# A change to a kernel

A Trainium2 kernel in Tile for eight cores. Each change is traced through the code before it is run; then its result is given, and at the end why.

## The inputs

From the reference program:

~~~python
D_MODEL = 1024
BATCH = 1
SEQ = 1024
DEPTH = 1
HEAD_DIM = 64
HEADS_PER_GROUP = 8
DILATED_GROUPS = ((128, 1), (512, 4), (2048, 16))
N_ATTN_HEADS = HEADS_PER_GROUP * len(DILATED_GROUPS)
ATTN_QKV_WIDTH = N_ATTN_HEADS * HEAD_DIM
ATTN_OUT_WIDTH = HEADS_PER_GROUP * HEAD_DIM
N_FOURIER_GROUPS = 4
FOURIER_GROUP_DIM = 128
FOURIER_WIDTH = N_FOURIER_GROUPS * FOURIER_GROUP_DIM
D_FF = 4 * D_MODEL
NUM_BUCKETS = 32
REL_MAX_DISTANCE = 1024
Q_OFF = 0
K_OFF = Q_OFF + ATTN_QKV_WIDTH
V_OFF = K_OFF + ATTN_QKV_WIDTH
F_OFF = V_OFF + ATTN_QKV_WIDTH
GA_OFF = F_OFF + FOURIER_WIDTH
GF_OFF = GA_OFF + D_MODEL
IN_WIDTH = GF_OFF + D_MODEL
DEEPNORM_ALPHA = (2 * DEPTH) ** 0.25
DEEPNORM_BETA = (8 * DEPTH) ** -0.25
LN_EPS = 1e-5
NEG_INF = -1e30
kernel_name = "hybrid_fourier_dilated_attn_encoder"
_drawn_inputs = setup_float32
def setup_float32(seed: int = 0) -> dict:
    key = jax.random.key(0)
    ks = jax.random.split(key, 16)
    f32 = jnp.float32
    nrm = lambda k, shape, scale: jax.random.normal(k, shape, f32) * scale
    return {
        "x": nrm(ks[0], (BATCH, SEQ, D_MODEL), 1.0),
        "rel_bias": nrm(ks[1], (NUM_BUCKETS, N_ATTN_HEADS), 0.1),
        "w_in": nrm(ks[2], (DEPTH, D_MODEL, IN_WIDTH), D_MODEL ** -0.5),
        "w_fourier_out": nrm(ks[3], (DEPTH, FOURIER_WIDTH, D_MODEL), DEEPNORM_BETA * FOURIER_WIDTH ** -0.5),
        "w_attn_out": nrm(ks[4], (DEPTH, ATTN_OUT_WIDTH, D_MODEL), DEEPNORM_BETA * ATTN_OUT_WIDTH ** -0.5),
        "w_out": nrm(ks[5], (DEPTH, D_MODEL, D_MODEL), DEEPNORM_BETA * D_MODEL ** -0.5),
        "ln1_g": 1.0 + nrm(ks[6], (DEPTH, D_MODEL), 0.02),
        "ln1_b": nrm(ks[7], (DEPTH, D_MODEL), 0.02),
        "w_up": nrm(ks[8], (DEPTH, D_MODEL, D_FF), D_MODEL ** -0.5),
        "b_up": nrm(ks[9], (DEPTH, D_FF), 0.02),
        "w_down": nrm(ks[10], (DEPTH, D_FF, D_MODEL), DEEPNORM_BETA * D_FF ** -0.5),
        "b_down": nrm(ks[11], (DEPTH, D_MODEL), 0.02),
        "ln2_g": 1.0 + nrm(ks[12], (DEPTH, D_MODEL), 0.02),
        "ln2_b": nrm(ks[13], (DEPTH, D_MODEL), 0.02),
    }
def setup_float32(seed=0):
    import zlib
    import numpy as np
    out = dict(_drawn_inputs(seed))
    spreads = {}
    factors = {'rel_bias': 8.0,
     'w_attn_out': 3.436,
     'ln1_b': 2.766,
     'b_up': 4.658,
     'b_down': 3.946,
     'ln2_g': 2.889,
     'ln2_b': 2.747}
    for name, (base, spread) in spreads.items():
        noise = np.random.default_rng([zlib.crc32(name.encode()), seed]).standard_normal(out[name].shape)
        drawn = base * np.exp(spread * noise) if base else spread * noise
        out[name] = __import__('jax').numpy.asarray(drawn.astype(out[name].dtype))
    for name, factor in factors.items():
        out[name] = (out[name] * factor).astype(out[name].dtype)
    return out
def setup_inputs():
    return {k: jnp.asarray(v).astype(jnp.bfloat16) for k, v in setup_float32(0).items()}
~~~

## The kernel

This version passes the check below. Lines that stand in the diff are not repeated here, as marked.

~~~python
import math
import numpy as np
import ml_dtypes
import concourse.bass as bass
from concourse import mybir
from concourse.masks import make_identity
BF = mybir.dt.bfloat16
F32 = mybir.dt.float32
ACT = mybir.ActivationFunctionType
OP = mybir.AluOpType
GROUPS = [list(range(8))]
ALPHA = 2.0 ** 0.25
EPS = 1e-5
NEG = -1e30
W = 384
CORES = ("core_a", "core_b", "hbm")
def input_shard_spec():
    return {
        "w_fourier_out": (None, None, CORES),
        "w_attn_out": (None, None, CORES),
        "w_up": (None, None, CORES),
        "b_up": (None, CORES),
        "w_down": (None, CORES, None),
    }
def _buckets(rel):
    n = np.abs(rel)
    n_f = np.maximum(n, 1).astype(np.float32)
    large = 8 + (np.log(n_f / 8) / math.log(1024 / 8) * 8).astype(np.int32)
    large = np.minimum(large, 15)
    return (np.where(rel > 0, 16, 0) + np.where(n < 8, n, large)).astype(np.int32)
def _bias_onehot():
    oh = np.zeros((33, 6, W), np.float32)
    for g, d in enumerate((1, 4, 16)):
        for rev in range(2):
            i = np.arange(W)
            rel = (192 - i) if rev else (i - 192)
            if g < 2:
                b, ok = _buckets(rel * d), np.abs(rel) <= 64
            else:
                b, ok = _buckets(rel // 2 * d), (rel % 2 == 0) & (np.abs(rel) <= 126)
            oh[b[ok], 2 * g + rev, i[ok]] = 1.0
# ... lines 42 to 55 stand in the diff
    t = np.stack([np.cos(a) / 32, np.sin(a) / 32], 0)
    return t.reshape(1024, 512).astype(ml_dtypes.bfloat16)
def _f32_consts():
    signs = ((1, 1, 1, 1), (1, -1, 1, -1), (1, 1, -1, -1), (1, -1, -1, 1))
    c = np.zeros((4, 128, 128), np.float32)
    for j, sg in enumerate(signs):
        for b in range(4):
            for b2 in range(4):
                for t in range(32):
                    c[j, 32 * b + t, 32 * b2 + t] = sg[b] / 4
    return np.ascontiguousarray(c.transpose(1, 0, 2)).reshape(128, 512)
def _red_onehot():
    c = np.zeros((128, 2, 32), np.float32)
    for s in range(2):
        for p in range(128):
            c[p, s, 16 * s + p % 16] = 1.0
    return c.reshape(128, 64).astype(ml_dtypes.bfloat16)
def _alt():
    r = np.where(np.arange(512) % 2 == 0, 1.0, -1.0) / 32
    return r.reshape(1, 512).astype(ml_dtypes.bfloat16)
def _weave(a, b):
    n, m = len(a), len(b)
    j = 0
    for i, f in enumerate(a):
        f()
        while j < m and (j + 1) * n <= (i + 1) * m:
            b[j]()
            j += 1
# ... lines 84 to 90 stand in the diff
    out = outs[0]
    pid = nc.sync.partition_id()
    oh_d = nc.inline_tensor(_bias_onehot(), name="oh_d")
    cd_d = nc.inline_tensor(_chan_dft(), name="cd_d")
    sd_d = nc.inline_tensor(_seq_dft(), name="sd_d")
# ... lines 96 to 101 stand in the diff
        tc.psum_pool(name="ps", bufs=1) as ps,
        tc.tile_pool(name="dr", bufs=1, space=bass.MemoryType.DRAM) as dr,
        nc.allow_non_contiguous_dma(reason="small strided loads"),
        nc.allow_low_precision(reason="bf16 max"),
    ):
        def mm_tile(dt=F32, n=512):
            return ps.tile([128, n], dt, name="mm", tag="mm", bufs=3)
        def s_tile():
            return ps.tile([128, 512], F32, name="s", tag="s", bufs=3)
        def acc_tile():
# ... lines 112 to 122 stand in the diff
            out=tab[0:32],
            in_=ins["rel_bias"].rearrange("b (g h) -> b g h", h=8)[:, :, bass.ds(pid, 1)].rearrange("b g o -> b (g o)"),
# ... lines 125 to 149 stand in the diff
        K = sb.tile([65, 3, 1024], BF, name="K")
        nc.gpsimd.memset(K[64:65], 1.0)
        mhalf = sb.tile([128, 2], F32, name="mhalf")
        nc.gpsimd.memset(mhalf[:], -0.5)
        svs = [sb.tile([128, 2, 8], F32, name=f"sv{i}") for i in range(6)]
        for sv in svs:
# ... lines 156 to 163 stand in the diff
        nc.sync.dma_start(out=alc[:], in_=al_d[0:1, 0:128].rearrange("o p -> p o"))
        wg = sb.tile([128, 8, 2, 128], BF, name="wg")
        for i in range(2):
            nc.sync.dma_start(out=wg[:, :, i, :], in_=w_in[:, :, 5120 + 1024 * i:6144 + 1024 * i][:, :, bass.ds(pid * 128, 128)])
        sd = sb.tile([128, 2, 4, 512], BF, name="sd", tag="sdd")
# ... lines 169 to 175 stand in the diff
        for h in range(2):
            for c in range(4):
                nc.sync.dma_start(
                    out=xr[32 * c:32 * c + 32, h],
                    in_=ins["x"][0, 512 * h:512 * h + 512, 256 * c:256 * c + 256][bass.ds(pid * 64, 64), :].rearrange("(q t) f -> t q f", q=2))
        gb = sb.tile([128, 5, 256], BF, name="gb")
        for i, nm in enumerate(("ln1_g", "ln1_b", "b_down", "ln2_g", "ln2_b")):
            for c in range(4):
                nc.sync.dma_start(out=gb[32 * c:32 * c + 32, i, :], in_=ins[nm][0:1, 256 * c:256 * c + 256].to_broadcast([32, 256]))
        bu16 = sb.tile([128, 4], BF, name="bu16")
        nc.sync.dma_start(out=bu16[:], in_=ins["b_up"][0].rearrange("(m p) -> p m", p=128))
        fc = sb.tile([128, 512], F32, name="fc")
        nc.sync.dma_start(out=fc[:], in_=fc_d[:, :])
        ro = sb.tile([128, 2, 32], BF, name="ro")
        nc.sync.dma_start(out=ro[:].rearrange("p s t -> p (s t)"), in_=ro_d[:, :])
        wu = sb.tile([128, 8, 512], BF, name="wu")
# ... lines 192 to 231 stand in the diff
                return t[:, 128 * i:128 * i + 128]
            if g == 1:
                s = 512 * (i // 4) + i % 4
                return t[:, s:s + 509:4]
            return t[:, i:i + 1017:8]
        mall = sb.tile([128, 24], F32, name="mall")
        def first_pass(g, i, dst):
            if g == 0:
                lo, hi = max(0, 128 * i - 64), min(1024, 128 * i + 192)
                kk, b0 = K[0:64, 0, lo:hi], lo - (128 * i - 64)
                bias = BT[:, 0, b0:b0 + hi - lo]
                n = hi - lo
            elif g == 1:
                h, r = divmod(i, 4)
                kk = K[0:64, 1, r + 4 * 64 * h:r + 4 * (64 * h + 191) + 1:4]
                bias = BT[:, 2, 64 - 64 * h:256 - 64 * h]
                n = 192
            else:
                kk = toks(K[0:64, 2, :], 2, i)
# ... lines 251 to 264 stand in the diff
            def mm(i, k):
                nc.tensor.matmul(p[:, 64 * i:64 * i + 64], toks(xT[:, k, :], g, i), wv[:, k, g, :], start=k == 0, stop=k == 7, skip_group_check=True)
                if i == 7 and k == 7:
                    nc.scalar.copy(V[:, g, :, 0:64], p[:].rearrange("p (i c) -> p i c", i=8))
            return [lambda i=i, k=k: mm(i, k) for i in range(8) for k in range(8)]
        def run(*lists):
# ... lines 271 to 294 stand in the diff
                nc.tensor.matmul(p[:], wg[:, k, i, :], xT[:, k, 512 * h:512 * h + 512], start=k == 0, stop=k == 7)
# ... lines 296 to 315 stand in the diff
            nc.vector.tensor_tensor(
# ... lines 317 to 330 stand in the diff
            nc.tensor.matmul(pz[:, 256 + 64 * t:320 + 64 * t], uo[:, 128 * t:128 * t + 128], cd[:, 64:128], start=True, stop=True, skip_group_check=True)
        pz1 = sm_tile([1, 64])
        nc.tensor.matmul(pz1[:], u_sb[:, 512:513], cd[:, 0:64], start=True, stop=True)
        zc = sb.tile([128, 4, 64], BF, name="zc")
        zs = sb.tile([128, 4, 64], BF, name="zs")
        zn = sb.tile([128, 4, 64], BF, name="zn")
# ... lines 337 to 345 stand in the diff
            nc.tensor.matmul(pf[0][64:128, :], zc[:, t, :], sd[:, 0, t, :], start=t == 0, stop=False, skip_group_check=True)
            nc.tensor.matmul(pf[1][0:64, :], zc[:, t, :], sd[:, 0, t, :], start=t == 0, stop=False, skip_group_check=True)
        for t in range(4):
            nc.tensor.matmul(pf[0][64:128, :], zn[:, t, :], sd[:, 1, t, :], start=False, stop=False, skip_group_check=True)
            nc.tensor.matmul(pf[1][0:64, :], zs[:, t, :], sd[:, 1, t, :], start=False, stop=False, skip_group_check=True)
        nc.tensor.matmul(pf[0][64:128, :], z1[:], al[:], start=False, stop=True, skip_group_check=True)
        nc.tensor.matmul(pf[1][0:64, :], z1[:], al[:], start=False, stop=True, skip_group_check=True)
        pe = sm_tile([64, 1])
        for t in range(4):
            nc.tensor.matmul(pe[:], zc[:, t, :], alc[:], start=t == 0, stop=False)
        nc.tensor.matmul(pe[:], z1[:], al[:, 0:1], start=False, stop=True)
# ... lines 357 to 362 stand in the diff
                lo, hi = max(512 * h, 128 * j - 64), min(512 * h + 512, 128 * j + 192)
                if lo < hi:
                    b0 = lo - (128 * j - 64)
                    r.append((0, j, hi - lo, BT[:, 1, b0:b0 + hi - lo], (lo, 1)))
            for rr in range(4):
                for kt in range(2):
                    lo, hi = max(128 * h, 128 * kt - 64), min(128 * h + 128, 128 * kt + 192)
                    b0 = lo - (128 * kt - 64)
                    r.append((1, kt * 4 + rr, hi - lo, BT[:, 3, b0:b0 + hi - lo], (rr + 4 * lo, 4)))
            for i in range(8):
                r.append((2, i, 64, BT[:, 5, 64 + 64 * h:128 + 64 * h], (512 * h + i, 8)))
            return r
        def view(t, start, step, n):
            return t[:, start:start + step * (n - 1) + 1:step] if step > 1 else t[:, start:start + n]
        def pack(regs):
            banks, cur, used = [], [], 0
            for r in regs:
                if used + r[2] > 512 or (cur and cur[0][0][0] != r[0]):
                    banks.append((cur, used))
                    cur, used = [], 0
                cur.append((r, used))
# ... lines 384 to 390 stand in the diff
            def scores(bi):
                regs, used = banks[bi]
                st = s_tile()
                for (g, kt, n, bias, (s0, sp)), o in regs:
                    nc.tensor.matmul(st[:, o:o + n], ident[:], bias, start=True, stop=False, skip_group_check=True)
                    nc.tensor.matmul(st[:, o:o + n], toks(K[0:65, g, :], g, kt), view(Q[0:65, g, :], s0, sp, n), start=False, stop=True, skip_group_check=True)
                pt = wk.tile([128, 512], BF, name="pt", tag="pt", bufs=3)
                nc.scalar.activation(pt[:, 0:used], st[:, 0:used], ACT.Exp, scale=0.125)
                pts.append(pt)
            def values(bi):
                regs, used = banks[bi]
                for ri, ((g, kt, n, bias, (s0, sp)), o) in enumerate(regs):
                    nc.tensor.matmul(
                        view(acc[:], s0 - 512 * h, sp, n), V[:, g, kt, :], pts[bi][:, o:o + n],
                        start=bi == 0 and ri == 0, stop=bi == len(banks) - 1 and ri == len(regs) - 1, skip_group_check=True)
            nb = len(banks)
            for b in range(nb + 2):
                if b < nb:
# ... lines 409 to 422 stand in the diff
            for r in range(8):
                nc.tensor.matmul(ya[:], wy[0:64, r, :], big[0:64, r, c], start=r == 0, stop=r == 7)
                nc.tensor.matmul(yf[:], wy[64:128, r, :], big[64:128, r, c], start=r == 0, stop=r == 7)
            m1 = wk.tile([128, 512], BF, name="m1", tag="m1", bufs=1)
            m2 = wk.tile([128, 512], BF, name="m2", tag="m2", bufs=1)
            mg = sb.tile([128, 512], BF, name=f"mg{h}")
            nc.vector.scalar_tensor_tensor(m1[:], tgs[h, 0][:], 1.0, ya[:], OP.add, OP.mult)
# ... lines 430 to 445 stand in the diff
            for q in range(nq):
# ... lines 447 to 455 stand in the diff
            for q in range(nq):
                nc.vector.scalar_tensor_tensor(dst[:, q, :], t[:, q, :], rstd[:, q:q + 1], gb[:, gi + 1, :], OP.mult, OP.add)
        hss = [sb.tile([128, 2, 256], BF, name=f"hs{h}") for h in range(2)]
        hls = [sb.tile([128, 8, 64], BF, name=f"hl{h}") for h in range(2)]
        hbs = [sb.tile([128, 2, 256], F32, name=f"hb{h}") for h in range(2)]
        def out_proj(h):
            po = acc_tile()
            for q in range(2):
                for r in range(8):
                    for c in range(4):
                        nc.tensor.matmul(
                            po[32 * c:32 * c + 32, 256 * q:256 * q + 256], mTs[h][:, r, 32 * q:32 * q + 32], wo[:, r, 256 * c:256 * c + 256],
                            start=r == 0, stop=r == 7, skip_group_check=True)
# ... lines 469 to 476 stand in the diff
                for c in range(2):
                    j = 2 * q + c
                    nc.tensor.transpose(pt[:, j * 128:(j + 1) * 128], hss[h][:, q, c * 128:(c + 1) * 128], ident[:])
            for q in range(2):
                dst = hls[h][:, :, 32 * q:32 * q + 32].rearrange("p (b c) t -> p c b t", c=2)
                src = pt[:, 256 * q:256 * q + 256].rearrange("p (c b t) -> p c b t", c=2, b=4)
                if q:
# ... lines 484 to 517 stand in the diff
        os_ = sb.tile([128, 4, 256], BF, name="os_")
        h1s = [sb.tile([128, 4, 512], BF, name=f"h1{h}", tag="wqh", bufs=2) for h in range(2)]
        def mlp_up(h, m):
            p = mm_tile()
            for k in range(8):
                nc.tensor.matmul(p[:].rearrange("p (r t) -> p r t", r=8), wu[:, k, m * 128:(m + 1) * 128], hTs[h][:, :, k * 64:(k + 1) * 64], start=k == 0, stop=k == 7)
            a = wk.tile([128, 512], BF, name="a", tag="a")
            nc.scalar.activation(a[:].rearrange("p (s r t) -> p r s t", s=4, r=8), p[:].rearrange("p (r s t) -> p r s t", r=8, s=4), ACT.Relu, bias=bu[:, m:m + 1])
            nc.vector.tensor_tensor(h1s[h][:, m, :], a[:], a[:], OP.mult)
        def mlp_down(cc, h, s):
            d = dd[:, s, :]
            for c in range(2):
                p = mm_tile()
                for m in range(4):
                    nc.tensor.matmul(p[:], h1s[h][:, m, 128 * s:128 * s + 128], wd[:, m, 512 * c:512 * c + 512], start=m == 0, stop=m == 3)
                if c:
                    nc.vector.tensor_copy(d[:, 512:1024], p[:])
                else:
                    nc.scalar.copy(d[:, 0:512], p[:])
            i = 4 * h + s
            inc = cc.remote_dma_broadcast_einops(e_all[:, i, :], d, remote_sem=cc.sems[i], rearrange="R (S t) f -> S (R t) f", sizes={"t": 16})
            cc.wait_inc(cc.sems[i], inc, acquire=[e_all[:, i, :]])
        def reduce(pr, h, s):
            for c in range(4):
# ... lines 542 to 583 stand in the diff
~~~

## The check

Each version is built for the chip and then run in the instruction-level simulator with its race detector on. The run must end, and the outputs must be finite and agree with the reference within bounds. A version can fail by a data race, a semaphore race, a deadlock, NaN or inf, wrong values, a read of memory that it has not written, or a refusal by the build. The simulator fills memory that was never written with NaN and refuses most reads of bytes that still belong to an earlier tile. Tile gives a tile its slot at its first write; tiles of one tag take their slots in the order in which the code first writes them, while other ready work may be reordered; a deadlock over slots is found when the kernel is built. The race detector takes semaphore waits and drains, with what follows from them, as order. Queue order serves between TensorE's matmuls and transposes, except in the row-tile case below; on another engine it does not order a compute instruction's write after an earlier compute instruction's read, whatever the distance. It also counts as data races, when nothing orders them, two engines on one PSUM bank and 32-partition quadrant, reads included; two matmuls from different row tiles of one tiling mode into one bank and quadrant; and two Pool instructions in which different Q7 cores both read or both write the same 16 partitions, the cores being counted from each operand's start partition. A wait on an engine's compute instruction covers its earlier compute instructions. Most reads of SBUF or PSUM bytes last written under another tensor's name are refused, padding included.

## Change 1, to the kernel above

~~~diff
--- before.py
+++ after.py
@@ -42,14 +42,18 @@
             oh[32, 2 * g + rev, i[~ok]] = NEG
     return oh.reshape(33, 6 * W).astype(ml_dtypes.bfloat16)
 def _chan_dft():
-    ch = np.arange(128)[:, None]
-    t = np.zeros((8, 128, 128), np.float64)
+    ch = np.arange(64)[:, None]
+    t = np.zeros((8, 64, 128), np.float64)
     for c in range(8):
-        j = 64 * (c % 2) + np.arange(64)[None, :]
+        j = 2 * np.arange(64)[None, :] + c % 2
         a = 2 * np.pi * ((ch * j) % 128) / 128
         t[c, :, 0:64] = np.cos(a) / math.sqrt(128)
         t[c, :, 64:128] = np.sin(a) / math.sqrt(128)
-    return t.reshape(8 * 128, 128).astype(ml_dtypes.bfloat16)
+    return t.reshape(8 * 64, 128).astype(ml_dtypes.bfloat16)
+def _fold_sign():
+    s = np.ones((8, 128), np.float32)
+    s[1::2] = -1.0
+    return s.reshape(1024, 1)
 def _seq_dft():
     s = np.arange(512)
     a = 2 * np.pi * ((s[:, None] * s[None, :]) % 1024) / 1024
@@ -84,7 +88,7 @@
     for f in b[j:]:
         f()
 def kernel(tc, ins, outs):
-    with tc.manual_schedule(engines={mybir.EngineType.PE}):
+    with tc.manual_schedule(engines={mybir.EngineType.PE, mybir.EngineType.Activation, mybir.EngineType.DVE, mybir.EngineType.Pool}):
         _kernel(tc, ins, outs)
 def _kernel(tc, ins, outs):
     nc = tc.nc
@@ -96,6 +100,7 @@
     fc_d = nc.inline_tensor(_f32_consts(), name="fc_d")
     ro_d = nc.inline_tensor(_red_onehot(), name="ro_d")
     al_d = nc.inline_tensor(_alt(), name="al_d")
+    sg_d = nc.inline_tensor(_fold_sign(), name="sg_d")
     with (
         tc.sbuf_pool(name="sb", bufs=1) as sb,
         tc.sbuf_pool(name="wk", bufs=2) as wk,
@@ -112,11 +117,16 @@
             return ps.tile([128, 512], F32, name="acc", tag="acc", bufs=1)
         def sm_tile(shape, dt=F32):
             return ps.tile(shape, dt, name="sm", tag="sm", bufs=1)
-        wz = sb.tile([128, 128], BF, name="wz")
+        wz = sb.tile([128, 512], BF, name="wz")
         nc.vector.memset(wz[:], 0.0)
-        pw = s_tile()
-        for i in range(40):
-            nc.tensor.matmul(pw[:, 0:128], wz[:], wz[:], start=True, stop=True, skip_group_check=True)
+        def warm(n, w):
+            pw = s_tile()
+            for i in range(n):
+                nc.tensor.matmul(pw[:, 0:w], wz[:, 0:128], wz[:, 0:w], start=True, stop=True, skip_group_check=True)
+        warm(24, 128)
+        w_in = ins["w_in"][0].rearrange("(k p) c -> p k c", p=128)
+        xk = sb.tile([128, 8, 128], BF, name="xk")
+        nc.sync.dma_start(out=xk[:], in_=ins["x"][0].rearrange("(t p) d -> p t d", p=128)[:, :, bass.ds(pid * 128, 128)])
         tab = sb.tile([33, 3], BF, name="tab")
         nc.vector.memset(tab[32:33], 1.0)
         nc.sync.dma_start(
@@ -125,25 +135,37 @@
         )
         oh = sb.tile([33, 6 * W], BF, name="oh", tag="early2")
         nc.scalar.dma_start(out=oh[:], in_=oh_d[:, :])
-        x_all = sb.tile([128, 8, 1024], BF, name="x_all", tag="big")
         wq = sb.tile([128, 8, 3, 128], BF, name="wq", tag="wqh", bufs=2)
         wv = sb.tile([128, 8, 3, 64], BF, name="wv", tag="wqh", bufs=2)
-        w_in = ins["w_in"][0].rearrange("(k p) c -> p k c", p=128)
-        xin = ins["x"][0].rearrange("(t p) d -> t p d", p=128)
         def head_cols(sec, g):
             o = 1536 * sec + 512 * g
             return w_in[:, :, o:o + 512][:, :, bass.ds(pid * 64, 64)]
-        for t in range(4):
-            nc.sync.dma_start(out=x_all[:, t, :], in_=xin[t])
         for g in range(3):
             for c in range(2):
                 nc.sync.dma_start(out=wq[:, :, g, 64 * c:64 * c + 64], in_=head_cols(c, g))
-        for t in range(4, 8):
-            nc.sync.dma_start(out=x_all[:, t, :], in_=xin[t])
         for g in range(3):
             nc.sync.dma_start(out=wv[:, :, g, :], in_=head_cols(2, g))
         ident = sb.tile([128, 128], BF, name="ident")
         make_identity(nc, ident[:])
+        xm = sb.tile([128, 1024], BF, name="xm")
+        xT = sb.tile([128, 8, 1024], BF, name="xT", tag="xt")
+        big = sb.tile([128, 8, 1024], BF, name="bigr", tag="big")
+        mTs = [sb.tile([128, 8, 64], BF, name=f"mTall{h}") for h in range(2)]
+        hTs = [sb.tile([128, 8, 512], BF, name=f"hT{h}") for h in range(2)]
+        cm = tc.collective(replica_groups=GROUPS, shared_outs=[xT[:], big[:], mTs[0][:], mTs[1][:], hTs[0][:]], sems=9)
+        cc = cm.__enter__()
+        def send(i, dst, src, cc=cc, **kw):
+            inc = cc.remote_dma_broadcast_einops(dst, src, remote_sem=cc.sems[i], **kw)
+            cc.wait_inc(cc.sems[i], inc, acquire=[dst])
+        ag = dict(repeat="R p f -> S p R f")
+        px = mm_tile(BF, 1024)
+        for t in range(8):
+            nc.tensor.transpose(px[:, t * 128:(t + 1) * 128], xk[:, t, :], ident[:])
+        nc.vector.tensor_copy(xm[:, 0:256], px[:, 0:256])
+        nc.scalar.copy(xm[:, 256:512], px[:, 256:512])
+        nc.vector.tensor_copy(xm[:, 512:1024], px[:, 512:1024])
+        for i, (a, b) in enumerate(((0, 256), (256, 512), (512, 1024))):
+            send(i, xT[:, :, a:b], xm[:, a:b], **ag)
         V = sb.tile([128, 3, 8, 128], BF, name="V")
         nc.gpsimd.memset(V[:, :, :, 64:128], 1.0)
         Q = sb.tile([65, 3, 1024], BF, name="Q")
@@ -156,8 +178,10 @@
             nc.gpsimd.memset(sv[:], math.sqrt(EPS))
         wf = sb.tile([128, 8, 128], BF, name="wf")
         nc.sync.dma_start(out=wf[:], in_=w_in[:, :, 4608:5120][:, :, bass.ds((pid // 2) * 128, 128)])
-        cd = sb.tile([128, 128], BF, name="cd")
-        nc.sync.dma_start(out=cd[:], in_=cd_d[bass.ds(pid * 128, 128), :])
+        sg = sb.tile([128, 1], F32, name="sg")
+        nc.sync.dma_start(out=sg[:], in_=sg_d[bass.ds(pid * 128, 128), :])
+        cd = sb.tile([64, 128], BF, name="cd")
+        nc.sync.dma_start(out=cd[:], in_=cd_d[bass.ds(pid * 64, 64), :])
         al = sb.tile([1, 512], BF, name="al")
         nc.sync.dma_start(out=al[:], in_=al_d[:, :])
         alc = sb.tile([128, 1], BF, name="alc")
@@ -169,7 +193,9 @@
         nc.sync.dma_start(out=sd[:].rearrange("p f t s -> p (f t) s"), in_=sd_d[:, :].rearrange("(f t p) s -> p (f t) s", f=2, p=128))
         wy = sb.tile([128, 8, 128], BF, name="wy")
         nc.sync.dma_start(out=wy[0:64], in_=ins["w_attn_out"][0].rearrange("(r e) c -> e r c", e=64))
-        nc.sync.dma_start(out=wy[64:128], in_=ins["w_fourier_out"][0].rearrange("(r e) c -> e r c", e=64))
+        for i in range(2):
+            nc.sync.dma_start(
+                out=wy[64:128, i:8:2, :], in_=ins["w_fourier_out"][0].rearrange("(g m p) c -> m p g c", g=4, p=2)[:, i])
         wo = sb.tile([128, 8, 1024], BF, name="wo")
         nc.sync.dma_start(out=wo[:], in_=ins["w_out"][0].rearrange("(k p) c -> p k c", p=128))
         xr = sb.tile([128, 2, 2, 256], BF, name="xr")
@@ -192,40 +218,31 @@
         nc.sync.dma_start(out=wu[:], in_=ins["w_up"][0].rearrange("(k p) c -> p k c", p=128))
         wd = sb.tile([128, 4, 1024], BF, name="wd")
         nc.sync.dma_start(out=wd[:], in_=ins["w_down"][0].rearrange("(k p) c -> p k c", p=128))
-        bu = sb.tile([128, 4], F32, name="bu")
-        nc.gpsimd.tensor_copy(bu[:], bu16[:])
-        xa = sb.tile([128, 2, 512], F32, name="xa")
-        nc.gpsimd.tensor_scalar(xa[:], xr[:].rearrange("p h q f -> p h (q f)"), ALPHA, 0.0, OP.mult, OP.add)
         tabr = sb.tile([33, 3, 128], BF, name="tabr")
         nc.vector.tensor_copy(tabr[:], tab[:].unsqueeze(2).to_broadcast([33, 3, 128]))
         vsb = sb.tile([128, 6, W], BF, name="vsb", tag="early")
         for i in range(6):
             p = mm_tile()
             nc.tensor.matmul(p[:, 0:W], tabr[:, i // 2, :], oh[:, i * W:(i + 1) * W], start=True, stop=True)
-            nc.scalar.activation(vsb[:, i, :], p[:, 0:W], ACT.Copy, scale=8.0)
+            if i % 2:
+                nc.scalar.activation(vsb[:, i, :], p[:, 0:W], ACT.Copy, scale=8.0)
+            else:
+                nc.vector.tensor_scalar(vsb[:, i, :], p[:, 0:W], 8.0, None, OP.mult)
         vdr = dr.tile([6, 128 * W], BF, name="vdr")
         nc.scalar.dma_start(out=vdr[:].rearrange("v (p w) -> p v w", p=128), in_=vsb[:])
         toe = vdr[:, 128:128 + 128 * (W - 1)].rearrange("v (p w) -> p v w", w=W - 1)
         BT = sb.tile([128, 6, 256], BF, name="BT")
         nc.gpsimd.dma_start(out=BT[:], in_=toe[:, :, 0:256])
-        xT = sb.tile([128, 8, 1024], BF, name="xT", tag="xt")
-        def transpose_x(t):
-            p = mm_tile(BF, 1024)
-            for k in range(8):
-                nc.tensor.transpose(p[:, k * 128:(k + 1) * 128], x_all[:, t, k * 128:(k + 1) * 128], ident[:])
-            dst = xT[:, :, t * 128:(t + 1) * 128]
-            src = p[:].rearrange("p (k c) -> p k c", k=8)
-            if t % 2 == 0:
-                nc.vector.tensor_copy(dst, src)
-            else:
-                nc.scalar.copy(dst, src)
+        warm(4, 512)
+        def evac_qk(n, g, p):
+            nc.scalar.copy(Q[0:64, g, n * 512:(n + 1) * 512], p[0:64, :])
+            nc.vector.tensor_copy(K[0:64, g, n * 512:(n + 1) * 512], p[64:128, :])
         def proj_qk(n, g):
             p = mm_tile()
             def mm(k):
                 nc.tensor.matmul(p[:], wq[:, k, g, :], xT[:, k, n * 512:(n + 1) * 512], start=k == 0, stop=k == 7)
                 if k == 7:
-                    nc.scalar.copy(Q[0:64, g, n * 512:(n + 1) * 512], p[0:64, :])
-                    nc.vector.tensor_copy(K[0:64, g, n * 512:(n + 1) * 512], p[64:128, :])
+                    evac_qk(n, g, p)
             return [lambda k=k: mm(k) for k in range(8)]
         def toks(t, g, i):
             if g == 0:
@@ -251,14 +268,18 @@
                 bias = BT[:, 4, 64:192]
                 n = 128
             nc.tensor.matmul(dst[:, 0:n], toks(Q[0:64, g, :], g, i), kk, start=True, stop=True, skip_group_check=True)
-            junk = wk.tile([128, 256], BF, name="junk", tag="junk")
             c = g * 8 + i
-            nc.vector.tensor_tensor_reduce(junk[:, 0:n], dst[:, 0:n], bias, 1.0, NEG, OP.add, OP.max, mall[:, c:c + 1])
+            def reduce():
+                junk = wk.tile([128, 256], BF, name="junk", tag="junk")
+                nc.vector.tensor_tensor_reduce(junk[:, 0:n], dst[:, 0:n], bias, 1.0, NEG, OP.add, OP.max, mall[:, c:c + 1])
+            return reduce
         def first_pass_pairs(g):
             def pair(i):
                 st = s_tile()
-                first_pass(g, i, st[:, 0:256])
-                first_pass(g, i + 1, st[:, 256:512])
+                r0 = first_pass(g, i, st[:, 0:256])
+                r1 = first_pass(g, i + 1, st[:, 256:512])
+                r0()
+                r1()
             return [lambda i=i: pair(i) for i in range(0, 8, 2)]
         def proj_v(g):
             p = mm_tile()
@@ -271,24 +292,21 @@
             for l in lists:
                 for f in l:
                     f()
-        for t in range(4):
-            transpose_x(t)
-        run(proj_qk(0, 0), proj_qk(0, 1), proj_qk(0, 2))
-        for t in range(4, 8):
-            transpose_x(t)
+        pq = [mm_tile() for g in range(3)]
+        for i in range(2):
+            for g in range(3):
+                for k in range(8):
+                    nc.tensor.matmul(pq[g][:, 256 * i:256 * i + 256], wq[:, k, g, :], xT[:, k, 256 * i:256 * i + 256], start=k == 0, stop=k == 7, skip_group_check=True)
+                if i:
+                    evac_qk(0, g, pq[g])
+        fp0, fp1, fp2 = (first_pass_pairs(g) for g in range(3))
         run(proj_qk(1, 0))
-        fp0, fp1, fp2 = (first_pass_pairs(g) for g in range(3))
-        _weave(proj_qk(1, 1), fp0[0:3])
-        _weave(proj_qk(1, 2), fp0[3:4] + fp1[0:2])
+        _weave(proj_qk(1, 1), fp0[0:1])
+        _weave(proj_qk(1, 2), fp0[1:2])
         v0, v1, v2 = proj_v(0), proj_v(1), proj_v(2)
-        _weave(v0, fp1[2:4])
-        _weave(v1 + v2, fp2)
-        u_sb = sb.tile([128, 1024], BF, name="u_sb")
-        def proj_u(n):
-            p = mm_tile()
-            for k in range(8):
-                nc.tensor.matmul(p[:], wf[:, k, :], xT[:, k, n * 512:(n + 1) * 512], start=k == 0, stop=k == 7)
-            nc.scalar.copy(u_sb[:, n * 512:(n + 1) * 512], p[:])
+        _weave(v0 + v1 + v2, fp0[2:] + fp1 + fp2)
+        w64 = sb.tile([128, 8, 64], BF, name="w64")
+        u_sb = sb.tile([64, 1024], BF, name="u_sb")
         def gate(h, i):
             p = mm_tile()
             for k in range(8):
@@ -296,20 +314,33 @@
             tg = sb.tile([128, 512], BF, name=f"tg{h}{i}")
             nc.scalar.activation(tg[:], p[:], ACT.Tanh, scale=0.5)
             return tg
-        proj_u(0)
         mneg = sb.tile([128, 24], BF, name="mneg")
         nc.vector.tensor_scalar(mneg[:], mall[:], -1.0, None, OP.mult)
+        nc.vector.scalar_tensor_tensor(w64[:], wf[:, :, 64:128], sg[:, 0:1], wf[:, :, 0:64], OP.mult, OP.add)
         pm = sm_tile([24, 128], BF)
         nc.tensor.transpose(pm[:], mneg[:], ident[:])
         mT = sb.tile([24, 128], BF, name="mT")
         nc.vector.tensor_copy(mT[:], pm[:])
         mrow = sb.tile([65, 24, 128], BF, name="mrow", tag="early")
         nc.scalar.dma_start(out=mrow[64:65], in_=mT[:])
+        nc.scalar.preload_act_table_set("natural_log_exp_and_others")
+        pu = mm_tile()
+        for k in range(8):
+            for n in range(2):
+                nc.tensor.matmul(pu[64 * n:64 * n + 64, :], w64[:, k, :], xT[:, k, n * 512:(n + 1) * 512], start=k == 0, stop=k == 7, skip_group_check=True)
+        nc.scalar.copy(u_sb[:, 0:512], pu[0:64, :])
+        nc.vector.tensor_copy(u_sb[:, 512:1024], pu[64:128, :])
+        ue = sb.tile([64, 512], BF, name="ue")
+        uo = sb.tile([64, 512], BF, name="uo")
+        nc.gpsimd.memset(uo[:, 0:1], 0.0)
+        nc.gpsimd.tensor_copy(ue[:, 0:1], u_sb[:, 0:1])
+        nc.vector.tensor_tensor(ue[:, 1:512], u_sb[:, 1:512], u_sb[:, 1023:512:-1], OP.add)
+        nc.vector.tensor_tensor(uo[:, 1:512], u_sb[:, 1:512], u_sb[:, 1023:512:-1], OP.subtract)
         mr0 = mrow[64:65, 0:8, :].rearrange("o a b -> o (a b)")
         mr1 = mrow[64:65, 8:16, :].rearrange("o (h r) p -> o h p r", h=2)
         mr2 = mrow[64:65, 16:24, :].rearrange("o r n -> o n r")
         mt = sb.tile([65, 1024], BF, name="mt", tag="early2")
-        for h in range(2):
+        def union_max(h):
             sl = slice(512 * h, 512 * h + 512)
             nc.vector.tensor_tensor(
                 mt[64:65, sl].rearrange("o (p r) -> o p r", r=4), mr0[:, sl].rearrange("o (p r) -> o p r", r=4), mr1[:, h], OP.min)
@@ -317,14 +348,7 @@
                 Q[64:65, 0, sl].rearrange("o (n r) -> o n r", r=8), mt[64:65, sl].rearrange("o (n r) -> o n r", r=8), mr2[:, 64 * h:64 * h + 64, :], OP.min)
             nc.scalar.copy(Q[64:65, 1, sl], Q[64:65, 0, sl])
             nc.vector.tensor_copy(Q[64:65, 2, sl], Q[64:65, 0, sl])
-        proj_u(1)
-        ue = sb.tile([128, 512], BF, name="ue")
-        uo = sb.tile([128, 512], BF, name="uo")
-        nc.gpsimd.memset(uo[:, 0:1], 0.0)
-        nc.gpsimd.tensor_copy(ue[:, 0:1], u_sb[:, 0:1])
-        nc.vector.tensor_tensor(ue[:, 1:512], u_sb[:, 1:512], u_sb[:, 1023:512:-1], OP.add)
-        nc.vector.tensor_tensor(uo[:, 1:512], u_sb[:, 1:512], u_sb[:, 1023:512:-1], OP.subtract)
-        tgs = {(0, 0): gate(0, 0)}
+        tgs = {}
         pz = mm_tile()
         for t in range(4):
             nc.tensor.matmul(pz[:, 64 * t:64 * t + 64], ue[:, 128 * t:128 * t + 128], cd[:, 0:64], start=True, stop=True, skip_group_check=True)
@@ -337,9 +361,9 @@
         z1 = sb.tile([1, 64], BF, name="z1")
         nc.scalar.copy(zc[:].rearrange("p t j -> p (t j)"), pz[:, 0:256])
         nc.vector.tensor_scalar(zn[:].rearrange("p t j -> p (t j)"), pz[:, 256:512], -1.0, None, OP.mult)
+        nc.vector.tensor_copy(z1[:], pz1[:])
         nc.scalar.copy(zs[:].rearrange("p t j -> p (t j)"), pz[:, 256:512])
-        nc.vector.tensor_copy(z1[:], pz1[:])
-        tgs[0, 1] = gate(0, 1)
+        union_max(0)
         aF = sb.tile([128, 1024], BF, name="aF")
         pf = [s_tile(), s_tile()]
         for t in range(4):
@@ -357,6 +381,8 @@
         nc.scalar.copy(aF[64:128, 0:512], pf[0][64:128, :])
         nc.vector.tensor_copy(aF[64:128, 513:1024], pf[1][0:64, 511:0:-1])
         nc.vector.tensor_copy(aF[64:128, 512:513], pe[:])
+        send(3, big[64:128], aF[64:128, :], **ag)
+        union_max(1)
         def regions(h):
             r = []
             for j in range(8):
@@ -384,7 +410,8 @@
                 used += r[2]
             banks.append((cur, used))
             return banks
-        def second_pass(h):
+        def second_pass(h, hooks={}):
+            nc.scalar.preload_act_table_set("natural_log_exp_and_others")
             acc = acc_tile()
             banks = pack(regions(h))
             pts = []
@@ -409,14 +436,12 @@
                     scores(b)
                 if b >= 2:
                     values(b - 2)
-            nc.scalar.preload_act_table_set("natural_log_exp_and_others")
+                if b in hooks:
+                    hooks[b]()
             rec = wk.tile([64, 512], F32, name="rec", tag="rec", bufs=1)
             nc.scalar.activation(rec[:], acc[64:128, :], ACT.Ln)
             nc.scalar.activation(rec[:], rec[:], ACT.Exp, scale=-1.0)
             nc.vector.tensor_tensor(aF[0:64, 512 * h:512 * h + 512], acc[0:64, :], rec[:], OP.mult)
-        big = sb.tile([128, 8, 1024], BF, name="bigr", tag="big")
-        mTs = [sb.tile([128, 8, 64], BF, name=f"mTall{h}") for h in range(2)]
-        hTs = [sb.tile([128, 8, 512], BF, name=f"hT{h}") for h in range(2)]
         def merge(h):
             ya, yf = mm_tile(), mm_tile()
             c = slice(512 * h, 512 * h + 512)
@@ -430,16 +455,21 @@
             nc.vector.scalar_tensor_tensor(m2[:], tgs[h, 1][:], 1.0, yf[:], OP.add, OP.mult)
             nc.vector.tensor_tensor(mg[:], m1[:], m2[:], OP.add)
             return mg
-        def ln_stats(r, nq, sv):
+        def ln_a(r, nq):
             st6 = wk.tile([128, 2, 6], F32, name="st6", tag="st6")
             mv = wk.tile([128, 2, 2], F32, name="mv", tag="mv")
             for q in range(nq):
                 nc.vector.bn_stats(st6[:, q, :], r[:, q, :])
+            for q in range(nq):
                 nc.vector.bn_aggr(mv[:, q, :], st6[:, q, :])
+            return mv
+        def ln_b(mv, nq):
             pst = sm_tile([128, 2, 8])
             nc.tensor.matmul(pst[:, 0:nq, 0:2], fc[:, 0:128], mv[:, 0:nq, :], start=True, stop=True, skip_group_check=True)
             for j in range(3):
                 nc.tensor.matmul(pst[:, 0:nq, 2 + j], fc[:, 128 * (j + 1):128 * (j + 2)], mv[:, 0:nq, 0], start=True, stop=True, skip_group_check=True)
+            return pst
+        def ln_c(r, nq, gi, dst, sv, pst):
             nc.vector.tensor_copy(sv[:, 0:nq, 0:5], pst[:, 0:nq, 0:5])
             vv = wk.tile([128, 2], F32, name="vv", tag="vv")
             jk = wk.tile([128, 4], F32, name="jk", tag="jk")
@@ -447,9 +477,6 @@
                 nc.vector.tensor_tensor_reduce(jk[:], sv[:, q, 2:6], sv[:, q, 2:6], 1.0, sv[:, q, 1:2], OP.mult, OP.add, vv[:, q:q + 1])
             rstd = wk.tile([128, 2], F32, name="rstd", tag="rstd")
             nc.gpsimd.tensor_tensor(rstd[:, 0:nq], vv[:, 0:nq], mhalf[:, 0:nq], OP.pow)
-            return rstd
-        def ln_apply(r, nq, gi, dst, sv):
-            rstd = ln_stats(r, nq, sv)
             t = wk.tile([128, 2, 256], F32, name="lnt", tag="lnt", bufs=1)
             for q in range(nq):
                 nc.vector.scalar_tensor_tensor(t[:, q, :], r[:, q, :], sv[:, q, 0:1], gb[:, gi, :], OP.subtract, OP.mult)
@@ -469,8 +496,6 @@
             r1 = wk.tile([128, 2, 256], F32, name="r1", tag="r1")
             nc.vector.scalar_tensor_tensor(r1[:].rearrange("p q f -> p (q f)"), po[:], 0.5, xa[:, h, :], OP.mult, OP.add)
             return r1
-        def ln1(h, r1):
-            ln_apply(r1, 2, 0, hss[h], svs[h])
         def ln1_t(h):
             pt = mm_tile(BF, 512)
             for q in range(2):
@@ -484,34 +509,32 @@
                     nc.scalar.copy(dst, src)
                 else:
                     nc.vector.tensor_copy(dst, src)
+        def residual2(h):
             for q in range(2):
                 nc.vector.scalar_tensor_tensor(hbs[h][:, q, :], hss[h][:, q, :], ALPHA, gb[:, 2, :], OP.mult, OP.add)
+        a2a = dict(rearrange="R p S t -> S p R t")
         second_pass(0)
-        with tc.collective(
-            replica_groups=GROUPS, shared_outs=[big[:], mTs[0][:], mTs[1][:], hTs[0][:], hTs[1][:]], sems=7
-        ) as cc:
-            def send(i, dst, src, **kw):
-                inc = cc.remote_dma_broadcast_einops(dst, src, remote_sem=cc.sems[i], **kw)
-                cc.wait_inc(cc.sems[i], inc, acquire=[dst])
-            ag = dict(repeat="R p f -> S p R f")
-            send(0, big[64:128], aF[64:128, :], **ag)
-            send(1, big[0:64, :, 0:512], aF[0:64, 0:512], **ag)
-            second_pass(1)
-            send(2, big[0:64, :, 512:1024], aF[0:64, 512:1024], **ag)
-            mg = merge(0)
-            send(3, mTs[0][:], mg[:].rearrange("p (s t) -> p s t", s=8), rearrange="R p S t -> S p R t")
-            tgs[1, 0] = gate(1, 0)
-            tgs[1, 1] = gate(1, 1)
-            r1 = out_proj(0)
-            ln1(0, r1)
-            mg = merge(1)
-            send(4, mTs[1][:], mg[:].rearrange("p (s t) -> p s t", s=8), rearrange="R p S t -> S p R t")
+        send(4, big[0:64, :, 0:512], aF[0:64, 0:512], **ag)
+        bu = sb.tile([128, 4], F32, name="bu")
+        nc.gpsimd.tensor_copy(bu[:], bu16[:])
+        xa = sb.tile([128, 2, 512], F32, name="xa")
+        nc.gpsimd.tensor_scalar(xa[:], xr[:].rearrange("p h q f -> p h (q f)"), ALPHA, 0.0, OP.mult, OP.add)
+        tgs[0, 0] = gate(0, 0)
+        tgs[0, 1] = gate(0, 1)
+        mg = merge(0)
+        send(5, mTs[0][:], mg[:].rearrange("p (s t) -> p s t", s=8), **a2a)
+        tgs[1, 0] = gate(1, 0)
+        r1 = out_proj(0)
+        mv = ln_a(r1, 2)
+        tgs[1, 1] = gate(1, 1)
+        pst = ln_b(mv, 2)
+        ln_c(r1, 2, 0, hss[0], svs[0], pst)
+        def half0_h():
             ln1_t(0)
-            send(5, hTs[0][:], hls[0][:].rearrange("p b t -> p (b t)"), **ag)
-            r1 = out_proj(1)
-            ln1(1, r1)
-            ln1_t(1)
-            send(6, hTs[1][:], hls[1][:].rearrange("p b t -> p (b t)"), **ag)
+            send(6, hTs[0][:], hls[0][:].rearrange("p b t -> p (b t)"), **ag)
+        second_pass(1, {7: half0_h})
+        send(7, big[0:64, :, 512:1024], aF[0:64, 512:1024], **ag)
+        residual2(0)
         e_all = sb.tile([128, 8, 1024], BF, name="e_all", tag="xt")
         oa = sb.tile([128, 4, 8, 256], BF, name="oa", tag="big")
         dd = sb.tile([128, 4, 1024], BF, name="dd", tag="sdd")
@@ -542,42 +565,65 @@
                 nc.tensor.matmul(
                     pr[32 * c:32 * c + 32, 0:256], ro[:, s % 2, :], e_all[:, 4 * h + s, 256 * c:256 * c + 256],
                     start=s % 2 == 0, stop=s % 2 == 1, skip_group_check=True)
-        def finish(cc, h, q, pr):
-            i = 2 * h + q
+        def fin_a(h, q, pr):
             r2 = wk.tile([128, 1, 256], F32, name="r2", tag="r2")
             nc.vector.tensor_tensor(r2[:, 0, :], pr[:, 0:256], hbs[h][:, q, :], OP.add)
-            ln_apply(r2, 1, 3, os_[:, i:i + 1, :], svs[2 + i])
-            inc = cc.remote_dma_broadcast_einops(oa[:, i], os_[:, i, :], remote_sem=cc.sems[8 + i], repeat="R p f -> S p R f")
-            cc.wait_inc(cc.sems[8 + i], inc, acquire=[oa[:, i]])
+            return r2, ln_a(r2, 1)
+        def fin_c(cc, h, q, r2, pst):
+            i = 2 * h + q
+            ln_c(r2, 1, 3, os_[:, i:i + 1, :], svs[2 + i], pst)
+            send(8 + i, oa[:, i], os_[:, i, :], cc=cc, **ag)
             for c in range(4):
                 o = out[0, 512 * h:512 * h + 512, 256 * c:256 * c + 256].rearrange("(r q t) f -> q t r f", r=8, q=2)
-                (nc.sync if c % 2 else nc.scalar).dma_start(out=o[q], in_=oa[32 * c:32 * c + 32, i])
-        with tc.collective(replica_groups=GROUPS, shared_outs=[e_all[:], oa[:]], sems=12, stream="mlp") as cc:
-            for m in range(4):
-                mlp_up(0, m)
-            for s in range(4):
-                mlp_down(cc, 0, s)
-            mlp_up(1, 0)
+                (nc.scalar if c % 2 and i == 3 else nc.sync).dma_start(out=o[q], in_=oa[32 * c:32 * c + 32, i])
+        mlp_up(0, 0)
+        mg = merge(1)
+        send(8, mTs[1][:], mg[:].rearrange("p (s t) -> p s t", s=8), **a2a)
+        cm.__exit__(None, None, None)
+        mlp_up(0, 1)
+        mlp_up(0, 2)
+        r1 = out_proj(1)
+        mv = ln_a(r1, 2)
+        mlp_up(0, 3)
+        pst = ln_b(mv, 2)
+        ln_c(r1, 2, 0, hss[1], svs[1], pst)
+        with tc.collective(replica_groups=GROUPS, shared_outs=[e_all[:], oa[:], hTs[1][:]], sems=13, stream="mlp") as cc:
+            mlp_down(cc, 0, 0)
+            mlp_down(cc, 0, 1)
+            ln1_t(1)
+            send(12, hTs[1][:], hls[1][:].rearrange("p b t -> p (b t)"), cc=cc, **ag)
+            residual2(1)
+            mlp_down(cc, 0, 2)
             pr = s_tile()
             reduce(pr, 0, 0)
             reduce(pr, 0, 1)
-            mlp_up(1, 1)
-            finish(cc, 0, 0, pr)
+            r2, mv = fin_a(0, 0, pr)
+            mlp_down(cc, 0, 3)
+            pst = ln_b(mv, 1)
+            fin_c(cc, 0, 0, r2, pst)
+            mlp_up(1, 0)
             pr = s_tile()
             reduce(pr, 0, 2)
             reduce(pr, 0, 3)
+            r2, mv = fin_a(0, 1, pr)
+            mlp_up(1, 1)
+            pst = ln_b(mv, 1)
+            fin_c(cc, 0, 1, r2, pst)
             mlp_up(1, 2)
-            finish(cc, 0, 1, pr)
             mlp_up(1, 3)
             mlp_down(cc, 1, 0)
             mlp_down(cc, 1, 1)
             mlp_down(cc, 1, 2)
             pr = s_tile()
             reduce(pr, 1, 0)
+            reduce(pr, 1, 1)
             mlp_down(cc, 1, 3)
-            reduce(pr, 1, 1)
-            pr2 = s_tile()
-            reduce(pr2, 1, 2)
-            finish(cc, 1, 0, pr)
-            reduce(pr2, 1, 3)
-            finish(cc, 1, 1, pr2)
+            r2, mv = fin_a(1, 0, pr)
+            pst = ln_b(mv, 1)
+            fin_c(cc, 1, 0, r2, pst)
+            pr = s_tile()
+            reduce(pr, 1, 2)
+            reduce(pr, 1, 3)
+            r2, mv = fin_a(1, 1, pr)
+            pst = ln_b(mv, 1)
+            fin_c(cc, 1, 1, r2, pst)
~~~

### Trace

**Step 1, hunks in order.**
- `_chan_dft` shrinks to 64 rows per core; `_fold_sign` is new; `manual_schedule` now also fixes Activation, DVE and Pool order.
- `sg_d` is added; `wz` widens; `warm` uses the `s` tag; `xk` loads one channel slice of x.
- `x_all` goes. The first collective opens early with `sems=9`; x is transposed through `px` (tag `mm`) and gathered into `xT` by sends 0 to 2.
- `sg`, `cd` [64,128], and `wy[64:128]` loaded in two strided parts.
- `bu` and `xa` move later; `vsb` evacuation alternates engines; `transpose_x` goes; `evac_qk` is split out.
- First-pass reductions are deferred; `pq` fills three `mm` tiles; weaves are regrouped.
- `w64`, `u_sb` [64,1024] and `pu` are new; `union_max` is called twice; gates move.
- Send 3 for the Fourier half; `second_pass(h, hooks={})`.
- LayerNorm splits into `ln_a/b/c`; `residual2` is split off `ln1_t`.
- The tail is reordered, with sends 4 to 8 in the first collective; the second has `sems=13` and gets `hTs[1]`.

**Step 2, the folded DFT.** Does the fold keep the frequencies? Core c uses j = 2m + c%2. Channel ch+64 shifts the angle by πj, which multiplies cosine and sine by (-1)^(c%2). `w64` is `wf[:, :, 64:128] * sg + wf[:, :, 0:64]`, and `sg` is -1 on odd cores, so the sum is exact. For output rows, core r = 2g+i holds row 128g+2m+i; `"(g m p) c -> m p g c"` with `[:, i]`, placed in `wy[64:128, i:8:2, :]`, selects precisely that row. First trip g=0, i=0, m=0 gives row 0; last trip g=3, i=1, m=63 gives 511. Shapes match at [64,4,128].

**Step 3, `pu`.** Two groups with `start=k == 0` interleave in one bank. n=0 writes partitions 0-63 and n=1 writes 64-127. The Trainium skill's PSUM page says a first matmul clears bits only over the quadrants it writes, so groups in different quadrants do not disturb each other. The Scalar and Vector evacuations also use different quadrants, which that page says do not collide. `ue[:, 1:512]` reads columns 1..511 and 1023..513, 511 each.

**Step 4, x path.** `px` is [128,1024] bf16, 2048 bytes, one bank. Slice t=0 fills columns 0-127, t=7 fills 896-1023. Core R's `xm` holds channels 128R+p for all tokens, and `"R p f -> S p R f"` puts it in `xT[p, R, f]`, the layout `wq[:, k]` expects. The three sends cover 0-256, 256-512 and 512-1024. Every column is written before its matmul, since `acquire=[dst]` names the same slice.

**Step 5, `pq`.** Half i=0 of each tile starts and finishes at k=7; half i=1 then starts in the same bank and clears bits. Does that lose half 0? Only bits are cleared, not data, and half 0 receives no later matmul. The three tiles exactly fill the three `mm` slots; the next `mm` tile waits for `evac_qk(0, 0, pq[0])`, which depends on nothing later.

**Step 6, semaphores.** First collective: 0, 1, 2, 3, 4, 5, 6, 7, 8, nine of nine. Second: 0-7 in `mlp_down`, 8-11 in `fin_c`, 12 for `hTs[1]`, thirteen of thirteen. No index is shared between two sends. Whether each of these sends is in fact issued is a separate question, since send 6 stands inside `half0_h`.

**Step 7, is `half0_h` called?** Its only call path is `second_pass(1, {7: half0_h})`, where the loop is `for b in range(nb + 2)` and the call is `if b in hooks: hooks[b]()`. It needs nb + 2 > 7, so nb of at least 6. `regions(1)` is counted by hand.
- Group 0, `lo, hi = max(512, 128j-64), min(1024, 128j+192)`: j=0,1,2 give nothing (j=2: 512 against 448). j=3: 512..576, 64. j=4: 512..704, 192. j=5: 576..832, 256. j=6: 704..960, 256. j=7: 832..1024, 192.
- Group 1, per `rr`: kt=0: 128..192, 64. kt=1: 128..256, 128. Four times.
- Group 2: eight of 64.

`pack` breaks where `used + r[2] > 512` or the group changes:
- bank 0: 64+192+256 = 512;
- bank 1: 256+192 = 448, then the group changes;
- bank 2: 64+128+64+128+64 = 448; adding 128 would give 576, so it breaks;
- bank 3: 128+64+128 = 320, then the group changes;
- bank 4: 8×64 = 512, appended after the loop.

So nb = 5, and b runs 0, 1, 2, 3, 4, 5, 6. The last trip b=6 does `values(4)`, the final bank. Key 7 is never reached.

**Step 8, consequences.** `half0_h` holds the only `ln1_t(0)` and the only `send(6, hTs[0][:], ...)`. The removed line `send(5, hTs[0][:], ...)` was the former writer; nothing else printed writes `hTs[0]`. Every core runs the same code, so no peer writes it either, and no wait on semaphore 6 is issued, so nothing there waits for ever.

The reader is `mlp_up(0, 0)`: `hTs[h][:, :, k * 64:(k + 1) * 64]` as moving operand, for k=0..7. It covers all of `hTs[0]`, a tile with `bufs=1` and its own name, listed only in `shared_outs`. It is therefore read with no write before it. `residual2(0)` reads `hss[0]`, which `ln_c` did write, so it is unaffected.

**Step 9, anything earlier?** The remaining places are briefly checked.
- `acc` has one slot: `acc`, `po`, `acc`, `po`, each read by Ln/DVE before the next first write in program order.
- `sm`: each `ln_b` is followed by its `ln_c` before the next `sm` tile.
- `early2`: `mt` follows `oh`, whose matmuls are long done. `big` now goes from `bigr` to `oa`, with `merge(1)` read before the second collective is entered.
- Fixed Pool order: the `pow` in `ln_c` follows `send(5)`, which needs only `merge(0)` on every core; no cycle appears.
- `union_max(1)` completes `Q[64:65]` on columns 512-1023 before `second_pass(1)`; `second_pass(0)` reads only columns below 512.
- `w64` scalar is fp32 [128,1], both tensors start at partition 0.

**Step 10, weighing.** The unfired hook is certain on every schedule: `hTs[0]` has no writer and is consumed in full by `mlp_up(0, 0)`. The first symptom should be a read of unwritten memory. If that read were let through, NaN would follow through the MLP, a second possibility; a build complaint about an unwritten tile is a third. The forecast is a failure as a read of memory never written.

Verdict before the run: it reads memory that it has not written, or goes out of bounds (chance of passing: 4 in 100).

### Result

The version read memory that it had not written, or went out of bounds.

~~~text
concourse.bass_interp.WorkerFailure: Worker process crashed during simulation: 1 (exit code 1), 2 (exit code 1), 3 (exit code 1), 4 (exit code 1), 5 (exit code 1), 6 (exit code 1), 7 (exit code 1), 8 (exit code 1)
Worker 1 raised RuntimeError: Attempt to read data for sbuf tensor hT0_164 (id: 18) accessed memory that's uninitialized
(The other workers' errors are in this exception's `raised`, and on stderr.)
~~~

## Trying a fix

Steps 7 and 8 found it. The message's hT0_164, reported by worker 1 of eight, is `hTs[0]`, read by `mlp_up(0, 0)`: key 7 lies outside b = 0..6, so `send(6, hTs[0][:], ...)` never runs. Key 4 names a trip that exists and keeps the overlap.

~~~diff
--- before.py
+++ after.py
@@ -533,5 +533,5 @@
             ln1_t(0)
             send(6, hTs[0][:], hls[0][:].rearrange("p b t -> p (b t)"), **ag)
-        second_pass(1, {7: half0_h})
+        second_pass(1, {4: half0_h})
         send(7, big[0:64, :, 512:1024], aF[0:64, 512:1024], **ag)
         residual2(0)
~~~

Trip 4 exists because nb is 5, so the transposes and send 6 are issued before `mlp_up(0, 0)`. The hook takes an `mm` slot, while the pass holds `s` and `acc`; its input `hss[0]` depends on no later instruction, so the fixed queues should form no cycle. All nine semaphores now have a send. The remaining risk is a race or a wrong value in the reordered second collective, which the crash may have hidden. Chance of passing: 82 in 100.

The patched version passed the check.

The run confirms that key 4 is reached and that the later reads, the second collective included, pass in the simulator; the patched version was not run on a chip. The patch cures the fault, gives up no part of the change and keeps the half-0 send inside the second pass. Keys 0 to 6 are all trips of the loop, so another such key is a further place to mend; none was run.

## Why change 1 failed

The deciding rule is the code's own loop bound: `if b in hooks: hooks[b]()` calls a hook only for a trip of `range(nb + 2)`, and Python drops any other key silently. Before the change `ln1_t(0)` and `send(5, hTs[0][:], ...)` stood inline, so no loop count could skip them. `wait_inc` sits inside `send`, so the skipped call also left the reader with nothing to wait for.

A chip would be harmed too: the program lacks the transfer, so the matmuls would use whatever SBUF held and half 0 would be wrong. Not run.

The trace in hindsight. Step 7 decided it by packing `regions(1)` by hand into five banks. Recounted, the bank totals, nb = 5 and the last trip b=6 hold, and so does step 8's chain to `mlp_up(0, 0)`.

Step 9's order for the one slot of `acc`, which is `acc`, `po`, `acc`, `po`, holds in the failing version, as `out_proj(0)` precedes `second_pass(1)`.

Steps 2 to 6 and 9 named no second fault; the patched version's pass fits them for the simulator. Where step 2 calls the folded sum exact, that holds for the algebra only: `w64` is a `BF` tile, so the sum is rounded when it is written, and the passing run shows that the results stay within the bounds. Step 7 used `for b in range(nb + 2)`, which is printed. What step 9 says of the fixed Pool order rested partly on builder behaviour that is not printed.

To carry over. When a change moves a producer into a callback keyed by a loop index, compute the loop's real trip count for that call and confirm the key is reached, since an unreached key removes both the write and the wait declared with it.
